# A change to a kernel

A Trainium2 kernel in Tile. Each change is traced through the code before it is run; then its result is given, and at the end why.

## The inputs

From the reference program:

~~~python
D_MODEL = 1024
BATCH = 1
SEQ = 512
DEPTH = 1
SSD_EXPAND = 2
D_INNER = SSD_EXPAND * D_MODEL
SSD_HEAD_DIM = 64
SSD_HEADS = D_INNER // SSD_HEAD_DIM
SSD_GROUPS = 4
SSD_HEADS_PER_GROUP = SSD_HEADS // SSD_GROUPS
D_STATE = 128
D_CONV = 5
SSD_CHUNK = 128
CONV_DIM = D_INNER + 2 * SSD_GROUPS * D_STATE
NORM_EPS = 1e-5
ATTN_HEAD_DIM = 64
DIL_PATTERNS = ((128, 1), (512, 4), (2048, 16))
N_PATTERNS = len(DIL_PATTERNS)
HEADS_PER_PATTERN = 4
ATTN_HEADS = N_PATTERNS * HEADS_PER_PATTERN
ATTN_WIDTH = ATTN_HEADS * ATTN_HEAD_DIM
ATTN_OUT_WIDTH = HEADS_PER_PATTERN * ATTN_HEAD_DIM
D_FF = 4 * D_MODEL
N_BRANCHES = 2
IN_SPLITS = (D_INNER, CONV_DIM, SSD_HEADS, SSD_HEADS, ATTN_WIDTH, ATTN_WIDTH, ATTN_WIDTH, N_BRANCHES * D_MODEL)
IN_COLS = sum(IN_SPLITS)
kernel_name = "hybrid_ssd_dilated_attn_gated_deepnorm"
_drawn_inputs = setup_inputs
def setup_inputs(seed: int = 0) -> dict:
    key = jax.random.key(seed)
    ks = jax.random.split(key, 24)
    beta = (8.0 * DEPTH) ** -0.25
    nrm = lambda k, shape: jax.random.normal(k, shape, dtype=jnp.float32)
    def dt_bias(k):
        dt = jnp.exp(jax.random.uniform(k, (SSD_HEADS,), minval=math.log(1e-3), maxval=math.log(1e-1)))
        return dt + jnp.log(-jnp.expm1(-dt))
    return {
        "x": nrm(ks[0], (BATCH, SEQ, D_MODEL)),
        "w_in": nrm(ks[1], (D_MODEL, IN_COLS)) * D_MODEL ** -0.5,
        "b_gate": 0.02 * nrm(ks[2], (N_BRANCHES * D_MODEL,)),
        "conv_w": nrm(ks[3], (D_CONV, CONV_DIM)) * D_CONV ** -0.5,
        "conv_b": 0.02 * nrm(ks[4], (CONV_DIM,)),
        "dt_bias_f": dt_bias(ks[5]),
        "dt_bias_b": dt_bias(ks[6]),
        "a_log_f": jnp.log(jax.random.uniform(ks[7], (SSD_HEADS,), minval=1.0, maxval=16.0)),
        "a_log_b": jnp.log(jax.random.uniform(ks[8], (SSD_HEADS,), minval=1.0, maxval=16.0)),
        "d_skip": 1.0 + 0.1 * nrm(ks[9], (SSD_HEADS,)),
        "ssd_norm_w": 1.0 + 0.1 * nrm(ks[10], (D_INNER,)),
        "w_proj_ssd": nrm(ks[11], (D_INNER, D_MODEL)) * D_INNER ** -0.5 * beta,
        "w_proj_attn": nrm(ks[12], (ATTN_OUT_WIDTH, D_MODEL)) * ATTN_OUT_WIDTH ** -0.5 * beta,
        "w_out": nrm(ks[13], (D_MODEL, D_MODEL)) * D_MODEL ** -0.5 * beta,
        "ln1_g": 1.0 + 0.1 * nrm(ks[14], (D_MODEL,)),
        "ln1_b": 0.02 * nrm(ks[15], (D_MODEL,)),
        "w_up": nrm(ks[16], (D_MODEL, D_FF)) * D_MODEL ** -0.5 * beta,
        "w_down": nrm(ks[17], (D_FF, D_MODEL)) * D_FF ** -0.5 * beta,
        "ln2_g": 1.0 + 0.1 * nrm(ks[18], (D_MODEL,)),
        "ln2_b": 0.02 * nrm(ks[19], (D_MODEL,)),
    }
def setup_inputs(seed=0):
    import zlib
    import numpy as np
    out = dict(_drawn_inputs(seed))
    spreads = {}
    factors = {'b_gate': 8.0,
     'conv_b': 8.0,
     'd_skip': 6.31,
     'ssd_norm_w': 3.61,
     'ln1_b': 2.86,
     'ln2_b': 2.859}
    for name, (base, spread) in spreads.items():
        noise = np.random.default_rng([zlib.crc32(name.encode()), seed]).standard_normal(out[name].shape)
        drawn = base * np.exp(spread * noise) if base else spread * noise
        out[name] = __import__('jax').numpy.asarray(drawn.astype(out[name].dtype))
    for name, factor in factors.items():
        out[name] = (out[name] * factor).astype(out[name].dtype)
    return out
~~~

## The kernel

This version passes the check below. Parts that the changes do not touch are left out, as marked.

~~~python
import math
from contextlib import ExitStack
import numpy as np
import concourse.bass as bass
import concourse.tile as tile
from concourse import mybir
from concourse._compat import with_exitstack
F32 = mybir.dt.float32
F32R = mybir.dt.float32r
AF = mybir.ActivationFunctionType
ALU = mybir.AluOpType
AX = mybir.AxisListType
P = 128
S = 512
D = 1024
KT = D // P
NCH = S // P
HEADS = 32
GROUPS = 4
HD = 64
EPS = 1e-5
ALPHA = 2.0 ** 0.25
NEG = -1e30
NU = 2
UP_ORDER = [range(8), [4, 5, 6, 7, 0, 1, 2, 3]]
DN_ORDER = [6, 7, 4, 5]
QT = 1.36
CS = 3
WARM = 9
PRIO = 100
TAIL = 4
QT = 1.36
QUOTA = [4, 4, 5, 15]
V_CW, V_CB, V_BG, V_DSK, V_NW = 0, 120, 144, 160, 176
def f32(ap):
    return ap.bitcast(F32)
@with_exitstack
def hybrid_layer_kernel(ctx: ExitStack, tc: tile.TileContext, t: dict, out: bass.AP):
    nc = tc.nc
    act, dve, pool, pe, dma = nc.scalar, nc.vector, nc.gpsimd, nc.tensor, nc.sync
    const = ctx.enter_context(tc.tile_pool(name="const", bufs=1))
    wp = ctx.enter_context(tc.tile_pool(name="wp", bufs=2))
    dram = ctx.enter_context(tc.tile_pool(name="dram", bufs=1, space=bass.MemoryType.DRAM))
    ident = const.tile([P, P], F32, name="ident")
    epsv = const.tile([P, 32], F32, name="epsv")
    pool.memset(epsv[:, 0:1], 4.0 * EPS)
    pool.memset(epsv[:, 1:2], EPS)
    dr_acr = dram.tile([64, S], F32, name="dr_acr")
    dr_ear = dram.tile([64, S], F32, name="dr_ear")
    dr_qk = dram.tile([12, P, S], F32, name="dr_qk")
    dr_v = dram.tile([S, 768], F32, name="dr_v")
    dr_gate = dram.tile([16, P, S], F32, name="dr_gate")
    dr_st = dram.tile([S, 8], F32, name="dr_st")
    dr_w0 = dram.tile([S, 4], F32, name="dr_w0")
    fillers = [("q", j) for j in range(6)] + [("k", j) for j in range(6)] + [("g", j) for j in range(16)]
    def col_tile(kind, j):
        base = {"z": 0, "x": 16, "B": 32, "C": 36, "q": 40, "k": 46, "g": 52}[kind]
        return t["w_in"][base + j]
    class Stream:
        def __init__(self):
            self.srcs, self.raw, self.hl, self.n, self.end = [], {}, {}, 0, None
        def add(self, ap, width=1024, hold=None):
            self.srcs.append((ap, width, hold))
        def load(self, i):
            if i < len(self.srcs) and i not in self.raw and (self.end is None or i < self.end):
                ap, width, hold = self.srcs[i]
                r = wp.tile([P, 1024], F32, name=f"wraw{i}", tag="wraw", bufs=3)
                if i:
                    dma.dma_start(r[:, :width], ap)
                else:
                    act.dma_start(r[:, :512], ap[:, :512])
                    dma.dma_start(r[:, 512:width], ap[:, 512:])
                self.raw[i] = r
        def prep(self, i):
            if i < len(self.srcs) and i not in self.hl and (self.end is None or i < self.end):
# ... lines 76 to 80 left out
                if hold:
                    h = held[hold[0]].tile([P, 1024], F32R, name=f"wh{i}", tag=f"h{hold[1]}", bufs=1)
                    l = held[hold[0]].tile([P, 1024], F32R, name=f"wl{i}", tag=f"l{hold[1]}", bufs=1)
                else:
                    h = wp.tile([P, 1024], F32R, name=f"wh{i}", tag="wh", bufs=2)
                    l = wp.tile([P, 1024], F32R, name=f"wl{i}", tag="wl", bufs=2)
                with tc.high_priority(PRIO):
# ... lines 88 to 90 left out
                    else:
# ... lines 92 to 94 left out
                        dve.tensor_sub(l[:, 512:width], r[:, 512:width], f32(h[:, 512:width]))
                self.hl[i] = (h, l)
        def get(self, ahead=1):
            i = self.n
            self.n += 1
            self.prep(i)
            for j in range(i, i + 4):
                self.load(j)
            for j in range(i + 1, i + 1 + ahead):
                self.prep(j)
            return self.hl.pop(i)
    held = {}
    ws = Stream()
    def quarters(ps, wh, wl, rs, late="w", first=True, last=True):
        sl = lambda w, k: w[:, k * P:(k + 1) * P]
        hh = [(sl(wh, k), rh) for k, (rh, rl) in enumerate(rs)]
        hl = [(sl(wh, k), rl) for k, (rh, rl) in enumerate(rs)]
        lh = [(sl(wl, k), rh) for k, (rh, rl) in enumerate(rs)]
        a, b = (hl, lh) if late == "w" else (lh, hl)
        seq = [p for pair in zip(hh, a) for p in pair] + b
        for n, (l, r) in enumerate(seq):
# ... lines 116 to 120 left out
    def mm3(ps, ls, rs, first=True, last=True, check=True):
        n = len(ls)
        for i, ((lh, ll), (rh, rl)) in enumerate(zip(ls, rs)):
            pe.matmul(ps, lh, rh, start=(first and i == 0), stop=False, skip_group_check=not check)
            pe.matmul(ps, lh, rl, start=False, stop=False, skip_group_check=not check)
            ins = pe.matmul(ps, ll, rh, start=False, stop=(last and i == n - 1), skip_group_check=not check)
        return ins
    edge = ctx.enter_context(tc.tile_pool(name="edge", bufs=1, side="right"))
    edge.tile([P, 56], F32, name="edge")
    yp_ctx = ExitStack()
    yp = yp_ctx.enter_context(tc.tile_pool(name="yp", bufs=1, side="right"))
    ys = [yp.tile([P, S], F32, name=f"y{j}", tag="y", bufs=17) for j in range(16)]
    ps_ctx = ExitStack()
    psp = ps_ctx.enter_context(tc.tile_pool(name="psp", bufs=2, space=bass.MemoryType.PSUM))
    def ps_tile(tag, name, bufs):
        return psp.tile([P, 512], F32, name=name, tag=tag, bufs=bufs)
    pa = ExitStack()
    cp = pa.enter_context(tc.tile_pool(name="cp", bufs=1))
    tri = cp.tile([P, 5, P], F32, name="tri")
    vec = cp.tile([P, 192], F32, name="vec")
    dtv = cp.tile([P, P], F32, name="dtv")
    t_le, t_ge, t_gt, t_lt, ones = (tri[:, i, :] for i in range(5))
    xp = pa.enter_context(tc.tile_pool(name="xp", bufs=1))
    sp = pa.enter_context(tc.tile_pool(name="sp", bufs=2))
# ... lines 145 to 167 left out
    xh = [xp.tile([P, S], F32R, name=f"xh{k}") for k in range(KT)]
    xl = [xp.tile([P, S], F32R, name=f"xl{k}") for k in range(KT)]
    xs_hl = list(zip(xh, xl))
    warm = sp.tile([P, S], mybir.dt.bfloat16, name="warm", tag="sq", bufs=2)
# ... lines 172 to 176 left out
    for k in range(KT):
        xr.append(sp.tile([P, S], F32, name=f"xr{k}", tag="x", bufs=8))
# ... lines 179 to 189 left out
    def split_x(k):
        if k < KT:
            with tc.high_priority(PRIO):
                for cs in ((slice(0, S),) if k else (slice(0, 256), slice(256, S))):
                    act.copy(xh[k][:, cs], xr[k][:, cs])
                dve.tensor_sub(xl[k], xr[k], f32(xh[k]))
    dve.tensor_scalar(vec[:, V_CW:V_DSK], vec[:, V_CW:V_DSK], 0.5, None, op0=ALU.mult)
    tok = cp.tile([P, NCH, P], F32, name="tok")
    acr = cp.tile([P, NCH, 64], F32, name="acr")
    wdec = cp.tile([P, NCH, 64], F32, name="wdec")
    etot = cp.tile([P, NCH, 64], F32, name="etot")
    def v_dt_stage():
# ... lines 202 to 207 left out
        for k in range(KT):
            wh, wl = ws.get()
            split_x(k + 2)
            for i in range(NCH):
# ... lines 212 to 220 left out
        na = sp.tile([P, 64], F32, name="na", tag="acc", bufs=2)
        act.activation(na, dtv[:, 64:128], AF.Exp)
        dve.tensor_scalar(na, na, -1.0, None, op0=ALU.mult)
        tl = lambda n: sp.tile([P, NCH, 64], F32, name="dt" + n, tag=n, bufs={"G1": 4, "U": 2, "sq": 2}.get(n, 1))
        xb, e, w1, d1 = tl("G1"), tl("G2"), tl("U"), tl("sq")
        for i in range(NCH):
            dve.tensor_add(xb[:, i, :], pd[i][:, 256:320], dtv[:, 0:64])
            vs = sp.tile([P, 2, S], F32, name=f"vs{i}", tag="be", bufs=2).rearrange("p a s -> p (a s)")
# ... lines 229 to 241 left out
    def cumsum_stage():
# ... lines 243 to 260 left out
        rows = sp.tile([64, S], F32, name="rows", tag="xw", bufs=1)
        act.copy(rows, pr[:64, :])
        dma.dma_start(dr_acr, rows)
        erows = sp.tile([64, S], F32, name="erows", tag="xwh", bufs=2)
# ... lines 265 to 267 left out
    def conv_silu(ps, ci, dst):
        w = lambda k: vec[:, V_CW + ci * 5 + k:V_CW + ci * 5 + k + 1]
        acc = sp.tile([P, S], F32, name=f"acc{ci}", tag="acc", bufs=2)
        act.activation(acc, ps, AF.Identity, bias=vec[:, V_CB + ci:V_CB + ci + 1], scale=w(2))
        for k, (o0, o1, i0, i1) in ((0, (2, S, 0, S - 2)), (1, (1, S, 0, S - 1)), (3, (0, S - 1, 1, S)), (4, (0, S - 2, 2, S))):
            dve.scalar_tensor_tensor(acc[:, o0:o1], ps[:, i0:i1], w(k), acc[:, o0:o1], op0=ALU.mult, op1=ALU.add)
        act.activation(dst, acc, AF.Tanh)
        dve.scalar_tensor_tensor(dst, dst, 1.0, acc, op0=ALU.add, op1=ALU.mult)
    def tile_task(kind, j):
        wh, wl = ws.get()
        ps = ps_tile("mm", f"ps_{kind}{j}", 3)
        yield from quarters(ps, wh, wl, xs_hl)
        evict(kind, j, ps)
        yield QT
    def evict(kind, j, ps):
        if kind == "x":
            dst = sp.tile([P, S], F32, name=f"x{j}", tag="x", bufs=8)
            conv_silu(ps, j, dst)
            fm["x", j] = dst
        elif kind in "BC":
            dst = sp.tile([P, S], F32, name=f"{kind}{j}", tag=kind, bufs=2)
# ... lines 289 to 294 left out
        elif kind == "g":
            st = xp.tile([P, S], F32, name=f"g{j}", tag="stage", bufs=2)
            act.activation(st, ps, AF.Tanh, scale=0.5, bias=vec[:, V_BG + j:V_BG + j + 1])
            dma.dma_start(dr_gate[j], st)
        else:
            st = xp.tile([P, S], F32, name=f"{kind}{j}", tag="stage", bufs=2)
# ... lines 301 to 307 left out
    def bg(seq):
        for k, j in seq:
            yield from tile_task(k, j)
    ch = lambda c: slice(c * P, (c + 1) * P)
    h3 = lambda ap: ap.rearrange("p (h d) -> p h d", h=8)
    tail = {}
    def norm(g):
        ps = ps_tile("tp", f"ps_ms{g}", 3)
        pe.matmul(ps, ones, tail[g], start=True, stop=True)
        rr = sp.tile([P, S], F32, name=f"rr{g}", tag="sq", bufs=2)
        act.activation(rr, ps, AF.Ln, bias=epsv[:, 0:1], scale=1.0 / 512.0)
        act.activation(rr, rr, AF.Exp, scale=-0.5)
        for j in range(4 * g, 4 * g + 4):
            dve.scalar_tensor_tensor(ys[j], ys[j], vec[:, V_NW + j:V_NW + j + 1], rr, op0=ALU.mult, op1=ALU.mult)
    def y_out(ys_):
        pys = []
        for n, (g, pr, xt, ms, sqs) in enumerate(ys_):
            py = ps_tile(*(("y", f"ps_y{4 * g + pr}", 2) if n < 2 else ("tp", f"ps_y{4 * g + pr}", 3)))
            for c in range(NCH):
                for hh in range(2):
                    hs = slice((pr * 2 + hh) * HD, (pr * 2 + hh + 1) * HD)
                    pe.matmul(py[hh * HD:(hh + 1) * HD, ch(c)], xt[c][:, hs], ms[hh][:, ch(c)], start=True, stop=True)
            pys.append(py)
        for (g, pr, xt, ms, sqs), py in zip(ys_, pys):
            j = 4 * g + pr
            dve.tensor_add(fm["x", j], fm["x", j], py)
    def gate(ys_):
        for g, pr, xt, ms, sqs in ys_:
            j = 4 * g + pr
            dve.tensor_mul(ys[j], ys[j], fm["x", j])
            sq = sp.tile([P, S], F32, name=f"sq{j}", tag="sq", bufs=2)
            act.activation(sq, ys[j], AF.Square)
            if pr:
                pool.tensor_add(sq, sq, sqs[-1])
            sqs.append(sq)
            tail[g] = sq
    late = [None]
    rows_of, be_of = {}, {}
    def load_rows(h):
        if h < HEADS:
            for d in range(2):
                rows_of[h, d] = sp.tile([P, S], F32, name=f"bc{h}_{d}", tag="bc", bufs=4)
                dma.dma_start(rows_of[h, d], dr_acr[d * 32 + h:d * 32 + h + 1, :].to_broadcast([P, S]))
    def load_be(j):
        if j < 16:
            be_of[j] = sp.tile([P, 2, S], F32, name=f"be{j}", tag="be", bufs=2)
            for hh in range(2):
                dma.dma_start(be_of[j][hh * HD:(hh + 1) * HD], dr_ear.rearrange("(d h) s -> h d s", d=2)[2 * j + hh:2 * j + hh + 1].to_broadcast([HD, 2, S]))
    def ssd(g):
        xs = [fm["x", 4 * g + j] for j in range(4)]
        B, C = fm["B", g], fm["C", g]
# ... lines 359 to 361 left out
        bth = sp.tile([P, S], F32R, name=f"bth{g}", tag="bth", bufs=1)
        btl = sp.tile([P, S], F32R, name=f"btl{g}", tag="btl", bufs=1)
# ... lines 364 to 369 left out
        for i, m in enumerate((t_le, t_ge)):
            cbm = sp.tile([P, NCH, P], F32, name=f"cb{i}_{g}", tag=f"cb{i}", bufs=1)
# ... lines 372 to 378 left out
        for c in range(NCH):
# ... lines 380 to 382 left out
            xtok = sp.tile([P, S], F32, name=f"xt{g}_{c}", tag="xt", bufs=4)
# ... lines 384 to 390 left out
        def weigh(i, d, c):
            hs = slice(d * 32 + g * 8, d * 32 + g * 8 + 8)
            xw = sp.tile([P, S], F32, name=f"xw{g}_{d}_{c}", tag="xw", bufs=1)
            dve.tensor_mul(h3(xw), h3(xt[c]), bc(wdec[:, c, hs]))
            xwh = sp.tile([P, S], F32R, name=f"xwh{g}_{d}_{c}", tag="xwh", bufs=2)
            xwl = sp.tile([P, S], F32R, name=f"xwl{g}_{d}_{c}", tag="xwl", bufs=2)
            ins = act.copy(xwh, xw)
            dve.tensor_sub(xwl, xw, f32(xwh))
            xws.append((xwh, xwl))
            return ins
        weigh(*steps[0])
        ready = late[0]
        for n, (i, d, c) in enumerate(steps):
# ... lines 404 to 410 left out
            pv = sp.tile([P, S], F32, name=f"pv{g}_{d}_{nx}", tag="pv", bufs=6)
# ... lines 412 to 422 left out
        def head(pr, hh):
            h = g * 8 + pr * 2 + hh
            bf, bb = rows_of.pop((h, 0)), rows_of.pop((h, 1))
            U = sp.tile([P, S], F32, name=f"U{h}", tag="U", bufs=2)
            tag, bufs = (("G1", 4), ("G1", 4), ("xwh", 2), ("xwl", 2))[pr]
            G1 = sp.tile([P, S], F32, name=f"G1_{h}", tag=tag, bufs=bufs)
# ... lines 429 to 439 left out
            else:
                G2 = sp.tile([P, S], F32, name=f"G2_{h}", tag="G2", bufs=1)
# ... lines 442 to 524 left out
    mx = mp.enter_context(tc.tile_pool(name="mx", bufs=1, reuse_waits="tile"))
    mixa = [mx.tile([P, S], F32, name=f"mixa{d}", tag="mix", bufs=9) for d in range(8)]
    mixl = []
    ath = [mx.tile([P, S], F32R, name=f"ath{i}") for i in range(2)]
    atl = [mx.tile([P, S], F32R, name=f"atl{i}") for i in range(2)]
    yhp = yp_ctx.enter_context(tc.tile_pool(name="yhp", bufs=1, side="right", reuse_waits="tile"))
    gp = yp_ctx.enter_context(tc.tile_pool(name="gp", bufs=2, side="right", reuse_waits="tile"))
    yh = [yhp.tile([P, S], F32R, name=f"yh{j}") for j in range(16)]
    yl = []
    for j in range(16):
        yl.append(yp.tile([P, S], F32R, name=f"yl{j}", tag="y", bufs=17))
# ... lines 536 to 539 left out
    ap = at_ctx.enter_context(tc.tile_pool(name="ap", bufs=1, reuse_waits="tile"))
    aq = at_ctx.enter_context(tc.tile_pool(name="aq", bufs=1, side="right", reuse_waits="tile"))
    def attention():
        vc = ap.tile([P, 4, 512], F32, name="vc")
        acs = [ap.tile([P, S], F32, name=f"ac{i}", tag="vf", bufs=2) for i in range(2)]
        v0 = ap.tile([P, 5, 256], F32, name="v0")
        qk, pt0 = {}, {}
        def tile_qk(n):
            qk[n] = [(ap if n % 2 else aq).tile([P, S], F32, name=f"{x}{n}", tag=f"{x}{n % 2}", bufs=1) for x in "qk"]
        def load_qk(n):
            dma.dma_start(qk[n][0], dr_qk[n])
            dma.dma_start(qk[n][1], dr_qk[6 + n])
        def tile_pt0(n):
            pt0[n // 4, n % 4] = ap.tile([P, 256], F32, name=f"pt0_{n // 4}{n % 4}")
# ... lines 554 to 558 left out
        b12 = ap.tile([P, 8, P], F32, name="b12")
        ptc = {(gg, jj): ap.tile([P, 4, P], F32, name=f"pt{gg}_{jj}") for gg in range(2) for jj in range(4)}
        tts = [ap.tile([P, 4, P], F32, name=f"tt{n}", tag="tt", bufs=3) for n in range(3)]
        st0 = ap.tile([P, NCH, 2, 4], F32, name="st0")
        stc = ap.tile([P, 2, 2, 4, 4], F32, name="stc")
        nm0 = ap.tile([P, NCH, 4], F32, name="nm0")
        nmc = ap.tile([P, 2, 4, 4], F32, name="nmc")
        s0 = ap.tile([P, 4, 2, 4], F32, name="s0")
        mxx = ap.tile([P, 4, 4], F32, name="mxx")
        wg = ap.tile([P, 3, 4, 4], F32, name="wg")
        td = ap.tile([P, 3, 4, 4], F32, name="td")
        w0 = ap.tile([P, NCH, 4], F32, name="w0")
        b0 = aq.tile([P, 4, 256], F32, name="b0")
# ... lines 572 to 574 left out
        load_qk(1)
        dma.dma_start(b12, t["bias12"])
        kr = [(max(0, P * b - 64), min(S, P * b + 192)) for b in range(NCH)]
        yield 4.0
        def pair_tiles(n, name):
            tag, bufs = (("tp", 3), ("y", 2))[n]
            return [ps_tile(tag, f"{name}_{hh}", bufs) for hh in range(2)]
# ... lines 582 to 610 left out
        for gg in range(2):
            for i in range(2):
# ... lines 613 to 622 left out
                for hh in range(2):
                    jj = i * 2 + hh
                    pt = ptc[gg, jj]
                    dve.tensor_add(pt, pss[hh].rearrange("p (r k) -> p r k", r=4), b12[:, gg * 4 + jj:gg * 4 + jj + 1, :].to_broadcast([P, 4, P]))
                    ms = stc[:, gg, 0, :, jj]
                    dve.reduce_max(ms, pt, axis=AX.X)
# ... lines 629 to 653 left out
        def tt_tile(name):
            nt[0] += 1
            n = nt[0] % 7
            if n < 4:
                return (aq, ap)[n // 2].tile([P, 4, P], F32, name=name, tag=("q0", "k0", "q1", "k1")[n], bufs=1)
            return ap.tile([P, 4, P], F32, name=name, tag="tt", bufs=3)
        def class_t(i, hh, gg):
            jj = 2 * i + hh
            pt = ptc[gg, jj]
            dve.tensor_mul(pt, pt, wg[:, 1 + gg, :, jj].unsqueeze(2).to_broadcast([P, 4, P]))
            ps = ps_tile("tp", f"ps_pt{gg}_{jj}", 3)
            for r in range(4):
                pe.transpose(ps[:, r * P:(r + 1) * P], pt[:, r, :], ident)
            tt = tt_tile(f"tt{gg}_{jj}")
            act.copy(tt.rearrange("p r q -> p (r q)"), ps)
            return tt
        def class_v(i, ptt):
            pcl[i] = ps_tile("y", f"ps_ac{i}", 2)
            for r in range(4):
                for gg in range(2):
                    for hh in range(2):
                        v = vc[:, r, (gg * 2 + i) * P + hh * HD:(gg * 2 + i) * P + (hh + 1) * HD]
                        pe.matmul(pcl[i][hh * HD:(hh + 1) * HD, r * P:(r + 1) * P], v, ptt[hh, gg][:, r, :], start=(gg == 0), stop=(gg == 1))
# ... lines 677 to 693 left out
        def near_v(i, b, tt):
            if b == 0:
                pn[i] = ps_tile("y", f"ps_an{i}", 2)
            for q, (c0, c1, ck) in enumerate(cuts[b]):
                for hh in range(2):
                    pr = slice(hh * HD, (hh + 1) * HD)
                    n = c1 - c0
                    pe.matmul(pn[i][pr, b * P:(b + 1) * P], v0[:n, ck, (2 * i + hh) * HD:(2 * i + hh + 1) * HD], tt[:n, q * 2 + hh, :], start=(q == 0), stop=(q == 1))
            if b == NCH - 1:
                merge(i)
        def merge(i):
            ac = acs[i]
            act.copy(ac.rearrange("p (i r) -> p i r", r=4), pcl[i].rearrange("p (r i) -> p i r", r=4))
            dve.tensor_add(ac, ac, pn[i])
            act.copy(ath[i], ac)
            dve.tensor_sub(atl[i], ac, f32(ath[i]))
        todo = []
        def later():
            while todo:
                todo.pop(0)()
# ... lines 714 to 729 left out
    def proj_a(d, i):
        wh, wl = ws.get()
        if i == 0:
            ps_a[d] = ps_tile("mm", f"ps_pa{d}", 3)
        ps = ps_a[d]
        yield from quarters(ps, wh, wl, y_hl[i * 8:i * 8 + 8], "y" if d == 0 else "w", i == 0, i == 1)
        if i == 1:
            ga = gp.tile([P, S], F32, name=f"ga{d}", tag="ga", bufs=3)
            dma.dma_start(ga, dr_gate[d])
            dve.scalar_tensor_tensor(mixa[d], ga, 1.0, ps, op0=ALU.add, op1=ALU.mult)
        yield QT
    def proj_b(d):
        wh, wl = wb[d // 4]
        o = (d % 4) * 2
        gb = gp.tile([P, S], F32, name=f"gb{d}", tag="ga", bufs=3)
        dma.dma_start(gb, dr_gate[8 + d])
        ps = ps_tile("tp", f"ps_pb{d}", 3)
        mm3(ps, [(wh[:, (o + k) * P:(o + k + 1) * P], wl[:, (o + k) * P:(o + k + 1) * P]) for k in range(2)], list(zip(ath, atl)))
        dve.scalar_tensor_tensor(gb, gb, 1.0, ps, op0=ALU.add, op1=ALU.mult)
        dve.tensor_add(gb, gb, mixa[d])
        mixl.append(mx.tile([P, S], F32R, name=f"mixl{d}", tag="mix", bufs=9))
        act.copy(mixh[d], gb)
        dve.tensor_sub(mixl[d], gb, f32(mixh[d]))
    def proj_bg(order):
        for d, i in order:
            yield from proj_a(d, i)
    with tc.manual_schedule(engines={mybir.EngineType.PE}):
        run(attention(), proj_bg(a_order[:12]), 73.0, 48 * QT)
    at_ctx.close()
    mh = mp.enter_context(tc.tile_pool(name="mh", bufs=1, reuse_waits="tile"))
    mixh = [mh.tile([P, S], F32R, name=f"mixh{d}") for d in range(8)]
    held["wo"] = mp.enter_context(tc.tile_pool(name="wop", bufs=1, reuse_waits="tile"))
    wb_ctx = ExitStack()
    held["wb"] = wb_ctx.enter_context(tc.tile_pool(name="wbp", bufs=1, reuse_waits="tile"))
    wb = [ws.get() for _ in range(2)]
    wo, wu = [], []
    for d, i, bs in ((6, 0, (0, 1)), (6, 1, (2, 3)), (7, 0, (4, 5)), (7, 1, (6, 7))):
        for _ in proj_a(d, i):
            pass
        wo.append(ws.get())
        for q in bs:
            proj_b(q)
    wb_ctx.close()
    yp_ctx.close()
    ps_ctx.close()
    lp = ctx.enter_context(tc.tile_pool(name="lp", bufs=1, side="right", reuse_waits="tile"))
    h1 = [lp.tile([P, D], F32, name=f"h1_{i}") for i in range(4)]
    st2 = [lp.tile([P, 3, 6], F32, name=f"st2_{i}") for i in range(4)]
    ht_ctx = ExitStack()
    hp = ht_ctx.enter_context(tc.tile_pool(name="hp", bufs=1, side="right", reuse_waits="tile"))
    ht = hp.tile([P, 2, KT, S], F32R, name="ht")
    hth, htl = ht[:, 0], ht[:, 1]
    hf_ctx = ExitStack()
    hf = hf_ctx.enter_context(tc.tile_pool(name="hf", bufs=1, side="right", reuse_waits="tile")).tile([P, KT, S], F32, name="hf")
    def load_ln(pool_, i):
        g = pool_.tile([P, 2, D], F32, name=f"ln{i}")
        dma.dma_start(g, t["ln"][2 * i:2 * i + 2].rearrange("(o a) d -> o a d", o=1).to_broadcast([P, 2, D]))
        return g
    def layer_norm(r, g, eps, tag):
        st = lp.tile([P, 2, 6], F32, name=f"st{tag}", tag="bst", bufs=2)
        mv = lp.tile([P, 32], F32, name=f"mv{tag}", tag="bmv", bufs=2)
        for i in range(2):
            dve.bn_stats(st[:, i, :], r[:, i * 512:(i + 1) * 512])
        dve.bn_aggr(mv[:, 0:2], st)
        act.activation(mv[:, 1:2], mv[:, 1:2], AF.Sqrt, bias=epsv[:, eps:eps + 1])
        dve.reciprocal(mv[:, 1:2], mv[:, 1:2])
        dve.scalar_tensor_tensor(r, r, mv[:, 0:1], g[:, 0, :], op0=ALU.subtract, op1=ALU.mult)
        dve.scalar_tensor_tensor(r, r, mv[:, 1:2], g[:, 1, :], op0=ALU.mult, op1=ALU.add)
    for b in range(NU, 4):
        ws.add(t["w_up"][b])
    ws.end = len(ws.srcs)
    for c in range(2):
        for i in DN_ORDER:
            ws.add(t["w_dn"][1, c, i], hold=("dn", i) if c else None)
    pw = ctx.enter_context(tc.tile_pool(name="pw", bufs=1, space=bass.MemoryType.PSUM, reuse_waits="tile"))
    def bank(n, name):
        return pw.tile([P, 512], F32, name=name, tag=f"b{n}", bufs=1)
    pso_b = [(6, 7), (5, 2), (3, 4), (0, 1)]
    pso_t = [bank(n, f"ps_o{n}") for n in range(8)]
    pso = [[pso_t[n] for n in b] for b in pso_b]
    def out_mm(i, k, wh, wl):
        ts_ = slice(i * P, (i + 1) * P)
        for c in range(2):
            cs = slice(c * 512, (c + 1) * 512)
            mm3(pso[i][c], [(mixh[k][:, ts_], mixl[k][:, ts_])], [(wh[:, cs], wl[:, cs])], first=(k == 0), last=(k == KT - 1))
    wu_ctx = ExitStack()
    held["wu"] = wu_ctx.enter_context(tc.tile_pool(name="wu", bufs=1, side="right", reuse_waits="tile"))
    for k in range(4):
        w = ws.get(2)
        if 0 < k <= NU:
            wu.append(ws.get(1))
        for i in range(4):
            out_mm(i, k, *w)
        if k == 0:
            g1 = load_ln(held["wu"], 0)
        dma.dma_start(h1[k], t["x"][k * P:(k + 1) * P, :])
    def out_tail(i):
        for k in range(4):
            out_mm(i, 4 + k, *wo[k])
            if i == 3 and k == 1:
                h1_transpose(1)
        for c in range(2):
            cs = slice(c * 512, (c + 1) * 512)
            dve.scalar_tensor_tensor(h1[i][:, cs], h1[i][:, cs], 2.0 * ALPHA, pso[i][c], op0=ALU.mult, op1=ALU.add)
        layer_norm(h1[i], g1, 0, f"a{i}")
    def h1_transpose(i):
        ts_ = slice(i * P, (i + 1) * P)
        for q in range(2):
            ps = bank(pso_b[i][q], f"ps_ht{i}{q}")
            for k in range(4):
                pe.transpose(ps[:, k * P:(k + 1) * P], h1[i][:, (q * 4 + k) * P:(q * 4 + k + 1) * P], ident)
            hs = hth[:, q * 4:q * 4 + 4, ts_]
            p3 = ps.rearrange("p (k s) -> p k s", k=4)
            act.copy(hs, p3)
            dve.tensor_sub(htl[:, q * 4:q * 4 + 4, ts_], p3, f32(hs))
            act.copy(hf[:, q * 4:q * 4 + 4, ts_], p3)
    ht_hl = [(hth[:, k, :], htl[:, k, :]) for k in range(KT)]
    pre = []
    def up_mm(ps, wh, wl, ts_):
        for _ in quarters(ps[:, ts_], wh, wl, [(h[:, ts_], l[:, ts_]) for h, l in ht_hl], "h"):
            pass
    def up_first(i):
        pre.append(bank((6, 7, 5, 2)[i], f"ps_u0_{i}"))
        up_mm(pre[i], *wu[i], slice(0, 256))
    out_tail(0)
    out_tail(1)
    out_tail(2)
    h1_transpose(0)
    out_tail(3)
    up_first(0)
    h1_transpose(2)
    up_first(1)
    h1_transpose(3)
    mp.close()
    fp = ctx.enter_context(tc.tile_pool(name="fp", bufs=1, reuse_waits="tile"))
    r2 = {}
    def up_block(ch, b):
        if b % 4 == 0:
            r2[ch, b // 4] = fp.tile([P, 4, S], F32, name=f"r{ch}_{b // 4}", tag=f"r{b // 4}", bufs=1 + b // 4)
        if ch == 0 and b < NU:
            ps = pre[b]
            up_mm(ps, *wu[b], slice(256, 512))
        else:
            ps = bank((0, 1)[b % 2], f"ps_u{ch}_{b}")
            up_mm(ps, *ws.get(), slice(0, 512))
        r = r2[ch, b // 4][:, b % 4, :]
        act.activation(r, ps, AF.Relu)
        act.activation(r, r, AF.Square)
    for b in range(NU):
        up_block(0, b)
    wu_ctx.close()
    LO, HI = slice(0, 256), slice(256, 512)
    mov = {"A11": (ht, 0, LO), "A12": (ht, 4, LO), "A22": (ht, 4, HI), "S3": (ht, 0, HI)}
    def act_split(name, src):
        if name == "S3":
            d = ht[:, :, 0:4, HI]
        else:
            d = fp.tile([P, 2, 4, 256], F32R, name=name)
            mov[name] = (d, 0, slice(0, 256))
        act.copy(d[:, 0], src)
        dve.tensor_sub(d[:, 1], src, f32(d[:, 0]))
    def act_sums():
        a11, a12, a21, a22 = hf[:, 0:4, LO], hf[:, 4:8, LO], hf[:, 0:4, HI], hf[:, 4:8, HI]
        dve.tensor_sub(a22, a21, a22)
        act_split("S1", a22)
        dve.tensor_sub(a21, a11, a21)
        dve.tensor_sub(a11, a22, a11)
        act_split("S2", a11)
        dve.tensor_add(a12, a12, a11)
        act_split("S4", a12)
        return a21
    PAIRS = [(0, 4), (0, 6)] + [(ch, b) for ch in range(1, 4) for b in (4, 6, 0, 2)]
    raw_w, op_w = {}, {}
    xw_ = {}
    def pair_load(n, j):
        if n < len(PAIRS):
            ch, b = PAIRS[n]
            raw_w[n, j] = wp.tile([P, 1024], F32, name=f"pr{n}_{j}", tag="wraw", bufs=3)
            dma.dma_start(raw_w[n, j], t["w_up"][ch * 8 + b + j])
    slot_n = [2]
    def slot(name):
        s_ = slot_n[0] % 3
        slot_n[0] += 1
        if s_ < 2:
            return [wp.tile([P, 1024], F32R, name=f"{name}{x}", tag=f"w{x}", bufs=2) for x in "hl"]
        return [fp.tile([P, 1024], F32R, name=f"{name}{x}", tag=f"x{x}", bufs=1) for x in "hl"]
    def wsplit(h, l, src):
        act.copy(h, src)
        dve.tensor_sub(l, src, f32(h))
    K0, K1 = slice(0, 512), slice(512, 1024)
    def pair_prep(n, e):
        if n >= len(PAIRS):
            return
        r0, r1 = raw_w[n, 0], raw_w.get((n, 1))
        if e == 0:
            h, l = slot(f"pa{n}")
            wsplit(h, l, r0)
            op_w[n, "B11"], op_w[n, "B21"] = (h, l, K0), (h, l, K1)
        elif e == 1:
            h, l = slot(f"pb{n}")
            dve.tensor_add(r0[:, K0], r0[:, K0], r1[:, K0])
            act.copy(h[:, K0], r0[:, K0])
            dve.tensor_add(r1[:, K0], r1[:, K0], r1[:, K1])
            dve.tensor_sub(l[:, K0], r0[:, K0], f32(h[:, K0]))
            dve.tensor_add(r0[:, K0], r0[:, K0], r1[:, K1])
            act.copy(h[:, K1], r0[:, K0])
            dve.tensor_add(r0[:, K1], r0[:, K1], r0[:, K0])
            dve.tensor_sub(l[:, K1], r0[:, K0], f32(h[:, K1]))
            op_w[n, "T1"], op_w[n, "T2"] = (h, l, K0), (h, l, K1)
        elif e == 2:
            h, l = slot(f"pc{n}")
            wsplit(h, l, r1)
            op_w[n, "T3"], op_w[n, "B22"] = (h, l, K0), (h, l, K1)
            pair_load(n + 1, 1)
        else:
            h, l = slot(f"pd{n}")
            wsplit(h[:, K0], l[:, K0], r0[:, K1])
            op_w[n, "T4"] = (h, l, K0)
            pair_load(n + 2, 0)
    def qmul(ps, a, n, w, first):
        src, k0, cs = mov[a]
        h, l, ws_ = op_w.pop((n, w))
        seq = [(h, x, k) for k in range(4) for x in range(2)] + [(l, 0, k) for k in range(4)]
        for i, (w_, x, k) in enumerate(seq):
            wk = slice(ws_.start + k * P, ws_.start + (k + 1) * P)
            pe.matmul(ps[:, LO], w_[:, wk], src[:, x, k0 + k, cs], start=(first and i == 0), stop=(i == 11), skip_group_check=not first)
    px = {}
    def half(n, f, cs):
        ch, b = PAIRS[n]
        b += f
        return r2[ch, b // 4][:, b % 4, cs]
    def temp(name):
        return fp.tile([P, 256], F32, name=name, tag=name[:2], bufs=1)
    def relu2(r):
        act.activation(r, r, AF.Relu)
        act.activation(r, r, AF.Square)
    def up_seg(n, seg):
        if not 0 <= n < len(PAIRS):
            return
        ch, b = PAIRS[n]
        if seg == 0:
            if b % 4 == 0:
                r2[ch, b // 4] = fp.tile([P, 4, S], F32, name=f"r{ch}_{b // 4}", tag=f"r{b // 4}", bufs=1 + b // 4)
            px[n] = [bank((6, 7)[n % 2], f"ps_x{n}"), None, None]
            x = px[n][0]
            qmul(x, "A11", n, "B11", True)
            px[n][1] = y = bank(5, f"ps_y{n}")
            qmul(y, "A12", n, "B21", True)
            v1 = temp(f"v1_{n}")
            act.copy(v1, x[:, LO])
            dve.tensor_add(half(n, 0, LO), y[:, LO], v1)
            act.activation(half(n, 0, LO), half(n, 0, LO), AF.Relu)
        elif seg == 1:
            px[n][2] = z = bank(2, f"ps_z{n}")
            x = px[n][0]
            qmul(z, "S1", n, "T1", True)
            qmul(x, "S2", n, "T2", False)
            v5, v2 = temp(f"v5_{n}"), temp(f"v2_{n}")
            act.copy(v5, z[:, LO])
            act.activation(v2, x[:, LO], AF.Copy, scale=-1.0)
            px[n] += [v5, v2]
        elif seg == 2:
            x, _, z, v5, v2 = px[n]
            if ch:
                qmul(x, "S3", n, "T3", False)
            qmul(z, "S4", n, "B22", False)
            if not ch:
                qmul(x, "S3", n, "T3", False)
            dve.scalar_tensor_tensor(half(n, 1, HI), x[:, LO], -1.0, v5, op0=ALU.mult, op1=ALU.add)
            dve.tensor_add(half(n, 1, LO), z[:, LO], v2)
            relu2(half(n, 1, slice(0, S)))
        else:
            x = px.pop(n)[0]
            qmul(x, "A22", n, "T4", False)
            act.activation(half(n, 0, HI), x[:, LO], AF.Relu)
            act.activation(half(n, 0, slice(0, S)), half(n, 0, slice(0, S)), AF.Square)
    wq_ctx = ExitStack()
    quarter = {}
    SLOTS = [dict(B11=0, B12=1, B22=2, B21=3), dict(B11=2, B12=1, B21=0, B22=3), dict(B11=3, B12=1, B21=2, B22=0)]
    def load_quarter(ch, name):
        if ch < 3:
            half_, c = int(name[1]) - 1, int(name[2]) - 1
            q = qp.tile([P, 2, 1024], F32, name=f"wq{ch}_{name}", tag=f"wq{SLOTS[ch][name]}", bufs=1)
            for j in range(2):
                dma.dma_start(q[:, j, :], t["w_dn"][ch // 2, c, (ch % 2) * 4 + half_ * 2 + j])
            quarter[ch, name] = q
    SEQ = [1, 5, 6, 3, 7, 2, 4]
    def acts(ch):
        return r2[ch, 0][:, :, LO], r2[ch, 1][:, :, LO], r2[ch, 0][:, :, HI], r2[ch, 1][:, :, HI]
    def operands(ch, p):
        a11, a12, a21, a22 = acts(ch)
        b11, b12, b21, b22 = [quarter[ch, x] for x in ("B11", "B12", "B21", "B22")]
        return {1: (a11, b11), 5: (a21, b11), 6: (a21, b11), 3: (a21, b22), 7: (a11, b12), 2: (a12, b21), 4: (a22, b11)}[p]
    def sums(ch, p):
        a11, a12, a21, a22 = acts(ch)
        b11, b12, b21, b22 = [quarter[ch, x] for x in ("B11", "B12", "B21", "B22")]
        if p == 1:
            pool.dma_start(b11, b12, accum_op=ALU.add)
            dve.tensor_sub(a21, a21, a22)
        elif p == 5:
            pool.dma_start(b11, b22, accum_op=ALU.add)
            pool.dma_start(b12, b22, accum_op=ALU.add)
            dve.tensor_sub(a21, a21, a11)
        elif p == 6:
            pool.dma_start(b11, b21, accum_op=ALU.add)
            dve.scalar_tensor_tensor(a11, a21, -1.0, a22, op0=ALU.mult, op1=ALU.subtract)
            dve.tensor_add(a21, a12, a21)
        load = {3: "B11", 7: "B12", 2: "B22", 4: "B21"}.get(p)
        if load:
            load_quarter(ch + 1, load)
    def split(ch, p):
        a, w = operands(ch, p)
        ah = fp.tile([P, 4, 256], F32R, name=f"ah{ch}{p}", tag="ah", bufs=2)
        al = fp.tile([P, 4, 256], F32R, name=f"al{ch}{p}", tag="al", bufs=2)
        act.copy(ah, a)
        dve.tensor_sub(al, a, f32(ah))
        wc = []
        for j in range(2):
            h = qp.tile([P, 1024], F32R, name=f"ch{ch}{p}{j}", tag="ch", bufs=2)
            l = qp.tile([P, 1024], F32R, name=f"cl{ch}{p}{j}", tag="cl", bufs=2)
            act.copy(h, w[:, j, :])
            dve.tensor_sub(l, w[:, j, :], f32(h))
            wc.append((h, l))
        return ah, al, wc
    def prepare(ch, n):
        if n == 7:
            ch, n = ch + 1, 0
        if ch == 3:
            return None
        ops = split(ch, SEQ[n])
        sums(ch, SEQ[n])
        return ops
    BANKS = {"X": (0, 1), "Z": (3, 4)}
    chain = {}
    OUTS = {1: ("X", (0, 0, 1)), 5: ("Z", (1, 1, 1)), 6: ("X", (0, 1, -1)), 3: ("Z", (0, 1, 1)), 7: ("X", (1, 1, -1)), 2: ("Z", (0, 0, 1)), 4: ("X", (1, 0, 1))}
    touched = set()
    def product(ch, p, ops):
        ah, al, wc = ops
        name, (rows, c, sign) = OUTS[p]
        first = p in (1, 5, 2)
        if first:
            chain[name] = [bank(n, f"ps_p{name}{ch}{p}_{n}") for n in BANKS[name]]
        pss = chain[name]
        for j in range(2):
            for q in range(2):
                ts_ = slice(q * P, (q + 1) * P)
                for kk in range(2):
                    ws_ = slice(kk * 512, kk * 512 + 512)
                    k = 2 * j + kk
                    mm3(pss[q], [(ah[:, k, ts_], al[:, k, ts_])], [(wc[j][0][:, ws_], wc[j][1][:, ws_])], first=(first and k == 0), last=(k == 3), check=first)
            if j == 0:
                yield
        op = ALU.add if sign > 0 else ALU.subtract
        for q, ps in enumerate(pss):
            h = h1[rows * 2 + q][:, c * 512:(c + 1) * 512]
            if (rows, c, q) in touched:
                dve.tensor_tensor(h, h, ps, op=op)
            else:
                touched.add((rows, c, q))
                dve.scalar_tensor_tensor(h, h, ALPHA, ps, op0=ALU.mult, op1=op)
    for b in range(NU, 4):
        up_block(0, b)
        if b == 2:
            s3 = act_sums()
            pair_load(0, 0)
            pair_load(0, 1)
    pair_load(1, 0)
    pair_prep(0, 0)
    pair_prep(0, 1)
    act_split("S3", s3)
    hf_ctx.close()
    qp = wq_ctx.enter_context(tc.tile_pool(name="qp", bufs=1, side="right", reuse_waits="tile"))
    load_quarter(0, "B11")
    load_quarter(0, "B12")
    with tc.manual_schedule(engines={mybir.EngineType.PE}):
        up_seg(0, 0)
        pair_prep(0, 2)
        up_seg(0, 1)
        pair_prep(0, 3)
        pair_prep(1, 0)
        up_seg(0, 2)
        up_seg(1, 0)
        pair_prep(1, 1)
        up_seg(0, 3)
        load_quarter(0, "B22")
        load_quarter(0, "B21")
        pair_prep(1, 2)
        up_seg(1, 1)
        pair_prep(1, 3)
        ops = split(0, SEQ[0])
        pair_prep(2, 0)
        up_seg(1, 2)
        up_seg(2, 0)
        pair_prep(2, 1)
        up_seg(1, 3)
        sums(0, SEQ[0])
    def down_next(c, n):
        return product(c, SEQ[n], ops)
    with tc.manual_schedule(engines={mybir.EngineType.PE}):
        for c in range(3):
            for q in range(4):
                n = c * 4 + q + 2
                if q:
                    up_seg(n - 1, 3)
                if n > 2:
                    up_seg(n, 0)
                pair_prep(n, 2)
                if q == 0:
                    up_seg(n, 1)
                    pair_prep(n, 3)
                pr = product(c, SEQ[2 * q], ops)
                next(pr)
                if q:
                    up_seg(n, 1)
                    pair_prep(n, 3)
                for _ in pr:
                    pass
                if q < 3:
                    ops = prepare(c, 2 * q + 1)
                pair_prep(n + 1, 0)
                up_seg(n, 2)
                if q < 3:
                    for _ in product(c, SEQ[2 * q + 1], ops):
                        pass
                    ops = prepare(c, 2 * q + 2)
                else:
                    if c == 2:
                        ws.end = None
                        ws.prep(ws.n)
                        ws.load(ws.n + 1)
                        ws.load(ws.n + 2)
                    up_seg(n, 3)
                    ops = prepare(c, 7)
                pair_prep(n + 1, 1)
    wq_ctx.close()
    ht_ctx.close()
    dn = held["dn"] = ctx.enter_context(tc.tile_pool(name="dn", bufs=1, side="right", reuse_waits="tile"))
    g2 = load_ln(dn, 1)
    ff = {}
    def split_pair(n):
        i = DN_ORDER[n] - 4
        src = r2[3, i // 2][:, (i % 2) * 2:(i % 2) * 2 + 2, :]
        if n % 2:
            fh = fp.tile([P, 2, S], F32R, name=f"fh{n}", tag="ah", bufs=2)
            fl = fp.tile([P, 2, S], F32R, name=f"fl{n}", tag="al", bufs=2)
        else:
            hl = fp.tile([P, 4, S], F32R, name=f"fhl{n}", tag="r1", bufs=2)
            fh, fl = hl[:, 0:2, :], hl[:, 2:4, :]
        act.copy(fh, src)
        dve.tensor_sub(fl, src, f32(fh))
        ff[n] = (fh, fl)
    def ln_half(i, c, mv):
        cs = slice(c * 512, (c + 1) * 512)
        dve.scalar_tensor_tensor(h1[i][:, cs], h1[i][:, cs], mv[:, 0:1], g2[:, 0, cs], op0=ALU.subtract, op1=ALU.mult)
        dve.scalar_tensor_tensor(h1[i][:, cs], h1[i][:, cs], mv[:, 1:2], g2[:, 1, cs], op0=ALU.mult, op1=ALU.add)
        dma.dma_start(out[i * P:(i + 1) * P, cs], h1[i][:, cs])
    def down_mm(ps, i, n, w, q, width):
        ts_ = slice(i * P, (i + 1) * P)
        for kk in range(2):
            ws_ = slice(kk * 512 + q * width, kk * 512 + (q + 1) * width)
            mm3(ps[:, :width], [(ff[n][0][:, kk, ts_], ff[n][1][:, kk, ts_])], [(w[0][:, ws_], w[1][:, ws_])], first=(n == 0 and kk == 0), last=(n == 3 and kk == 1))
    def add_out(ps, i, col, width, slot):
        hs = slice(col, col + width)
        dve.tensor_add(h1[i][:, hs], h1[i][:, hs], ps[:, :width])
        dve.bn_stats(st2[i][:, slot, :], h1[i][:, hs])
    for n in range(4):
        split_pair(n)
    pss = [bank(n, f"ps_d0_{n}") for n in (3, 4, 5, 2)]
    for n in range(4):
        w = ws.get()
        for i in range(4):
            down_mm(pss[i], i, n, w, 0, 512)
    wt = [ws.get() for _ in range(4)]
    for i in range(4):
        add_out(pss[i], i, 0, 512, 0)
    for i in range(4):
        parts = 2 if i == 3 else 1
        for q in range(parts):
            ps = bank((0, 1, 6, 7, 3)[i + q], f"ps_d1_{i}{q}")
            for n in range(4):
                down_mm(ps, i, n, wt[n], q, 512 // parts)
            add_out(ps, i, 512 + q * 256, 512 // parts, 1 + q)
        mv = lp.tile([P, 32], F32, name=f"mvb{i}", tag="bmv", bufs=2)
        dve.bn_aggr(mv[:, 0:2], st2[i][:, :1 + parts, :])
        act.activation(mv[:, 1:2], mv[:, 1:2], AF.Sqrt, bias=epsv[:, 1:2])
        dve.reciprocal(mv[:, 1:2], mv[:, 1:2])
        ln_half(i, 0, mv)
        ln_half(i, 1, mv)
def _constants():
    i = np.arange(P)
    le = (i[:, None] <= i[None, :]).astype(np.float32)
    ge, gt, lt = le.T, 1.0 - le, 1.0 - le.T
    tri = np.stack([np.eye(P), le, ge, gt, lt, np.ones((P, P))], axis=1).astype(np.float32)
    slopes = (2.0 ** (-8.0 * np.arange(1, 13) / 12)).astype(np.float32)
    d0 = np.abs(np.arange(256)[None, :] - 64 - i[:, None])
    b0 = np.where(d0[:, None, :] <= 64, -slopes[None, :4, None] * d0[:, None, :].astype(np.float32), NEG)
    dc = np.abs(i[:, None] - i[None, :])
    b1 = np.where(dc[:, None, :] <= 64, -slopes[None, 4:8, None] * (4 * dc)[:, None, :].astype(np.float32), NEG)
    ok2 = (i[:, None] % 4 == i[None, :] % 4)[:, None, :]
    b2 = np.where(ok2, -slopes[None, 8:12, None] * (4 * dc)[:, None, :].astype(np.float32), NEG)
    return tri, b0.astype(np.float32), np.concatenate([b1, b2], axis=1).astype(np.float32)
def _layout(a):
    c = np.ascontiguousarray
    def cols(w):
        k, n = w.shape
        return c(w.reshape(k // P, P, n // P, P).transpose(2, 1, 0, 3)).reshape(n // P, P, k)
    x = a["x"][0]
    w = a["w_in"]
    o = {}
    o["x"] = c(x)
    o["xT"] = c(x.T.reshape(KT, P, S).transpose(1, 0, 2))
    o["w_in"] = cols(np.concatenate([w[:, :5120], w[:, 5184:6720], w[:, 7488:]], axis=1))
    o["w_vd"] = c(np.concatenate([w[:, 6976:7488], w[:, 6720:6976], w[:, 5120:5184]], axis=1)).reshape(KT, P, 832)
    pp = lambda v: v.reshape(-1, P).T
    cw = a["conv_w"].T.reshape(24, P, 5).transpose(1, 0, 2).reshape(P, 120)
    dsk = np.repeat(a["d_skip"], HD)
    o["vec"] = c(np.concatenate([cw, pp(a["conv_b"]), pp(a["b_gate"]), pp(dsk), pp(a["ssd_norm_w"])], axis=1))
    o["dtv"] = c(np.concatenate([a["dt_bias_f"], a["dt_bias_b"], a["a_log_f"], a["a_log_b"]])).reshape(1, P)
    o["w_ps"] = c(cols(a["w_proj_ssd"]).reshape(8, P, 2, D).transpose(0, 2, 1, 3))
    o["w_pa"] = c(cols(a["w_proj_attn"]).reshape(2, 4, P, 256).transpose(0, 2, 1, 3)).reshape(2, P, 1024)
    o["w_out"] = c(a["w_out"].reshape(KT, P, D))
    o["w_up"] = cols(a["w_up"])
    o["w_dn"] = c(a["w_down"].reshape(2, 8, 2, P, 2, 512).transpose(0, 4, 1, 3, 2, 5)).reshape(2, 2, 8, P, 1024)
    o["ln"] = c(np.stack([a["ln1_g"], a["ln1_b"], a["ln2_g"], a["ln2_b"]]))
    o["tri"], o["bias0"], o["bias12"] = _constants()
    return o
def kernel(**inputs):
    import concourse.bacc as _bacc
    from concourse.bass_utils import run_bass_kernel_spmd as _run
    nc = _bacc.Bacc("TRN2", target_bir_lowering=False, num_devices=1)
    arrays, aps = {}, {}
    for name, a in _layout({k: np.asarray(v) for k, v in inputs.items()}).items():
        arrays[f"in_{name}_dram"] = a
        aps[name] = nc.dram_tensor(f"in_{name}_dram", a.shape, mybir.dt.from_np(a.dtype), kind="ExternalInput").ap()
    out = nc.dram_tensor("out_0_dram", (S, D), F32, kind="ExternalOutput").ap()
    with tile.TileContext(nc) as tc:
        hybrid_layer_kernel(tc, aps, out)
    r = _run(nc, [arrays], core_ids=[0])
    return np.asarray(r.results[0]["out_0_dram"]).reshape(1, S, D)
~~~

## The check

Each version is built for the chip and then run in the instruction-level simulator with its race detector on. The run must end, and the outputs must be finite and agree with the reference within bounds. A version can fail by a data race, a semaphore race, a deadlock, NaN or inf, wrong values, a read of memory that it has not written, or a refusal by the build. The simulator fills memory that was never written with NaN and refuses most reads of bytes that still belong to an earlier tile. Tile gives a tile its slot at its first write; tiles of one tag take their slots in the order in which the code first writes them, while other ready work may be reordered; a deadlock over slots is found when the kernel is built.

## Change 1, to the kernel above

~~~diff
--- before.py
+++ after.py
@@ -907,7 +907,13 @@
             raw_w[n, j] = wp.tile([P, 1024], F32, name=f"pr{n}_{j}", tag="wraw", bufs=3)
             dma.dma_start(raw_w[n, j], t["w_up"][ch * 8 + b + j])
     slot_n = [2]
+    LENT = {"pc0": 1, "pa2": 2, "pb2": 3}
     def slot(name):
+        if name in LENT:
+            both = qp.tile([P, 2, 1024], F32R, name=name, tag=f"wq{LENT[name]}", bufs=1)
+            return both[:, 0, :], both[:, 1, :]
+        if name in ("pa1", "pb1"):
+            return [qp.tile([P, 1024], F32R, name=f"{name}{x}", tag=f"c{x}", bufs=2) for x in "hl"]
         s_ = slot_n[0] % 3
         slot_n[0] += 1
         if s_ < 2:
@@ -1018,11 +1024,11 @@
         return r2[ch, 0][:, :, LO], r2[ch, 1][:, :, LO], r2[ch, 0][:, :, HI], r2[ch, 1][:, :, HI]
     def operands(ch, p):
         a11, a12, a21, a22 = acts(ch)
-        b11, b12, b21, b22 = [quarter[ch, x] for x in ("B11", "B12", "B21", "B22")]
+        b11, b12, b21, b22 = [quarter.get((ch, x)) for x in ("B11", "B12", "B21", "B22")]
         return {1: (a11, b11), 5: (a21, b11), 6: (a21, b11), 3: (a21, b22), 7: (a11, b12), 2: (a12, b21), 4: (a22, b11)}[p]
     def sums(ch, p):
         a11, a12, a21, a22 = acts(ch)
-        b11, b12, b21, b22 = [quarter[ch, x] for x in ("B11", "B12", "B21", "B22")]
+        b11, b12, b21, b22 = [quarter.get((ch, x)) for x in ("B11", "B12", "B21", "B22")]
         if p == 1:
             pool.dma_start(b11, b12, accum_op=ALU.add)
             dve.tensor_sub(a21, a21, a22)
@@ -1100,7 +1106,6 @@
     hf_ctx.close()
     qp = wq_ctx.enter_context(tc.tile_pool(name="qp", bufs=1, side="right", reuse_waits="tile"))
     load_quarter(0, "B11")
-    load_quarter(0, "B12")
     with tc.manual_schedule(engines={mybir.EngineType.PE}):
         up_seg(0, 0)
         pair_prep(0, 2)
@@ -1110,9 +1115,8 @@
         up_seg(0, 2)
         up_seg(1, 0)
         pair_prep(1, 1)
+        load_quarter(0, "B12")
         up_seg(0, 3)
-        load_quarter(0, "B22")
-        load_quarter(0, "B21")
         pair_prep(1, 2)
         up_seg(1, 1)
         pair_prep(1, 3)
@@ -1120,6 +1124,7 @@
         pair_prep(2, 0)
         up_seg(1, 2)
         up_seg(2, 0)
+        load_quarter(0, "B22")
         pair_prep(2, 1)
         up_seg(1, 3)
         sums(0, SEQ[0])
@@ -1136,6 +1141,8 @@
                 pair_prep(n, 2)
                 if q == 0:
                     up_seg(n, 1)
+                    if c == 0:
+                        load_quarter(0, "B21")
                     pair_prep(n, 3)
                 pr = product(c, SEQ[2 * q], ops)
                 next(pr)
~~~

### Trace

1. The hunks, in order.
- `slot`: `pc0`, `pa2`, `pb2` become one `qp` tile [P, 2, 1024] F32R in tags wq1, wq2, wq3 (bufs 1). `pa1`, `pb1` become h/l tiles in `qp` tags `ch`, `cl` (bufs 2). These five names return before `slot_n` advances.
- `operands`, `sums`: `quarter.get` returns None for a quarter not yet loaded.
- `load_quarter(0, "B12")` (wq1) moves to after `pair_prep(1, 1)`.
- `load_quarter(0, "B22")` (wq2) moves to after `up_seg(2, 0)`.
- `load_quarter(0, "B21")` (wq3) moves into the loop at c = 0, q = 0, after `up_seg(2, 1)`.

2. Names and space. `qp` is bound before the first call that uses it: `pair_prep(0, 0)` and `(0, 1)` take `pa0`, `pb0`, which do not touch `qp`. A lent tile is 2 × 1024 × 4 = 8192 bytes, the same as the F32 quarter of that tag. The ch/cl tiles keep shape, dtype and bufs 2. No tag grows. The same tag already mixes F32 and F32R in `"y"` and `"r1"`. The writers are `act.copy` and DVE ops into SBUF F32R; the readers on PE are matmul stationary slices on 128 partitions. Those operands are legal.

3. The rotation. `s_` runs 2, 0, 1 over the remaining names: pa0 = x, pb0 = w, pd0 = w, pc1 = x, pd1 = w, pc2 = w, pd2 = x, pa3 = w, pb3 = w, pc3 = x, pd3 = w. In the old code the k-th call got x when k % 3 = 0; pc2 was k = 10 (w), pd2 11 (w), pa3 12 (x). With five calls removed, pc2 is k = 5, pd2 6, pa3 7. The phase from pc2 on is therefore shifted by one. Is every slot's previous holder read before the new tile's readers are queued on PE?

4. For w: sequence x, wA, wB, x, wA, wB. So there tile k waits on tile k − 3 whatever the phase. In the steady loop each pair uses four calls, so pc(n) waits on pd(n−1), pd(n) on pa(n), pa(n+1) on pb(n), pb(n+1) on pc(n). This relation is the same as before the change, so the shift alters only which tag is used. In the loop, `up_seg(n - 1, 3)` precedes `pair_prep(n, 2)`; `up_seg(n, 0)` precedes `pair_prep(n, 3)`; `up_seg(n, 1)` precedes `pair_prep(n + 1, 0)`; `up_seg(n, 2)` precedes `pair_prep(n + 1, 1)`. Each release comes earlier in code order.

5. The first calls by hand. pd0 takes a w slot left by the stream. pc1 (x) waits on pa0, read in `up_seg(0, 0)`. pd1 waits on pb0, read in `up_seg(0, 1)`. pc2 waits on pd0, read in `up_seg(0, 3)`. pd2 waits on pc1, read in `up_seg(1, 2)`. pa3 waits on pd1, read in `up_seg(1, 3)`. pb3 waits on pc2, read in `up_seg(2, 2)`, which precedes `pair_prep(3, 1)`. All backward in code order.

6. The tail. Fourteen pairs exist with indices 0 to 9 only: `PAIRS` has 2 + 12 = 14 entries, so indices run 0 to 13, and n = c·4 + q + 2 ends at 13. There are 56 − 5 = 51 rotated calls, k = 0 to 50. pd13 is k = 50 (w), pc13 k = 49 (w), pb13 k = 48 (x). In the old code pd13 was k = 55 (w), pc13 54 (x), pb13 53 (w). At c = 2, q = 3, `ws.prep(ws.n)` takes a wh/wl slot after `up_seg(13, 2)` and before `up_seg(13, 3)`. The w holders are now pc13 and pd13. pc13 is read in `up_seg(13, 2)`, already issued, so a slot frees. pd13 stays until `up_seg(13, 3)`. No cycle. Part of `prep` is left out; its printed lines show the tags.

7. Tag wq1. `pc0` is written in `pair_prep(0, 2)`: `wsplit(h, l, r1)` fills both halves. It is read by `qmul` for B22 and T3 in `up_seg(0, 2)`. `load_quarter(0, "B12")` follows in code. The first reader of B12 is `pool.dma_start(b11, b12, ...)` in `sums(0, 1)`, after the load. The load sits on the sync queue and waits for PE's `up_seg(0, 2)`, which needs pc0 and raw (0, 1), loaded earlier. Behind it stand later loads and the output stores. Closed.

8. Tag wq2. `pa2` is fully written in `pair_prep(2, 0)` from raw (2, 0), loaded in `pair_prep(0, 3)`. It is read in `up_seg(2, 0)` as B11 and B21 of the pair. `load_quarter(0, "B22")` follows directly. Quarter B22 is first used in `sums(0, 5)` through `prepare(0, 1)`, later.

9. Tag wq3. `pb2` is written in `pair_prep(2, 1)`: h[K0], l[K0], h[K1], l[K1], all four parts. It is read in `up_seg(2, 1)` (T1, T2) at c = 0, q = 0, and `load_quarter(0, "B21")` follows. Quarter B21 is first used in `sums(0, 6)` through `prepare(0, 2)`, and in product 2. h and l now share one tile.

10. None values. `split(0, 1)` runs with B11, B12 loaded; `operands` builds tuples holding None and selects `(a11, b11)`. `sums(0, 1)` uses b11 and b12 only, with b21 None and unused. From `prepare(0, 1)` on all four exist. For later ch: B11 loads at p = 3, B12 at 7, B22 at 2, B21 at 4. `prepare(c, 7)` calls `split(ch + 1, 1)` after all four, in `SLOTS` untouched.

11. Tags ch/cl, two slots each. Order of first writes: pa1, pb1, ch010, ch011. pa1 is read in `up_seg(1, 0)`, pb1 in `up_seg(1, 1)`. `ops = split(0, SEQ[0])` comes after `up_seg(1, 1)`, so both holders' readers precede it on PE, and neither needs anything ACT or DVE does after `split`. `qp` opens over the space of `hf`, closed by `hf_ctx.close()`; with `reuse_waits="tile"` on `qp`, the lent writes that land on `hf`'s bytes are ordered behind `act_split("S3", s3)`. That read precedes `pair_prep(0, 2)` in code order and needs none of the lent tiles, so no cycle arises.

12. Tag wraw and PSUM. The `pair_load` calls and `bank` calls keep their places. `load_quarter(0, "B22")` on sync now precedes `pair_load(3, 1)`; it waits on `up_seg(2, 0)`, which needs no later load. `load_quarter(0, "B21")` precedes `pair_load(4, 0)` and waits on `up_seg(2, 1)`, whose raws (2, 0), (2, 1) were issued before. No values change: every operand is computed from the same sources.

13. Weighing. No unwritten read, no space growth and no slot cycle turned up. The riskiest new access is the DMA of quarter B21 into wq3, held by `pb2`; it is closed by `up_seg(n, 1)` standing directly before `load_quarter(0, "B21")`, with bufs 1 release tracking. Next is the shifted rotation at `ws.prep(ws.n)`, closed by `up_seg(n, 2)`. The residual risk is a slot deadlock from reordering on engines other than PE. The version should pass.

Verdict before the run: it passes the check (chance of passing: 85 in 100).

### Result

The version passed the check. It also gave the right result on a Trainium2 chip.

## Why change 1 passed

A near version deadlocked:

~~~text
DeadlockException: Deadlock detected!
Tile pa2_6839 (needed by I-6840, InstTensorCopy from kernel.py::923) is waiting for a slot of tag 'wq2' of pool 'qp' (bufs=1); all of that tag's slots are held by wq0_B22_6780.
Tile pr3_1_6933 (needed by I-6934, InstDMACopy from kernel.py::908) is waiting for a slot of tag 'wraw' of pool 'wp' (bufs=3); all of that tag's slots are held by pr2_0_6689, pr2_1_6790, pr3_0_6825.
Tile wq1_B12_7294 (needed by I-7295, InstDMACopy from kernel.py::1020) is waiting for a slot of tag 'wq1' of pool 'qp' (bufs=1); all of that tag's slots are held by wq0_B12_6763.
[cut]
~~~

From that version to this one:

~~~diff
--- before.py
+++ after.py
@@ -1025,9 +1025,9 @@
     def operands(ch, p):
         a11, a12, a21, a22 = acts(ch)
-        b11, b12, b21, b22 = [quarter[ch, x] for x in ("B11", "B12", "B21", "B22")]
+        b11, b12, b21, b22 = [quarter.get((ch, x)) for x in ("B11", "B12", "B21", "B22")]
         return {1: (a11, b11), 5: (a21, b11), 6: (a21, b11), 3: (a21, b22), 7: (a11, b12), 2: (a12, b21), 4: (a22, b11)}[p]
     def sums(ch, p):
         a11, a12, a21, a22 = acts(ch)
-        b11, b12, b21, b22 = [quarter[ch, x] for x in ("B11", "B12", "B21", "B22")]
+        b11, b12, b21, b22 = [quarter.get((ch, x)) for x in ("B11", "B12", "B21", "B22")]
         if p == 1:
             pool.dma_start(b11, b12, accum_op=ALU.add)
@@ -1118,6 +1118,4 @@
         load_quarter(0, "B12")
         up_seg(0, 3)
-        load_quarter(0, "B22")
-        load_quarter(0, "B21")
         pair_prep(1, 2)
         up_seg(1, 1)
@@ -1127,4 +1125,5 @@
         up_seg(1, 2)
         up_seg(2, 0)
+        load_quarter(0, "B22")
         pair_prep(2, 1)
         up_seg(1, 3)
@@ -1143,4 +1142,6 @@
                 if q == 0:
                     up_seg(n, 1)
+                    if c == 0:
+                        load_quarter(0, "B21")
                     pair_prep(n, 3)
                 pr = product(c, SEQ[2 * q], ops)
~~~

The most exposed place was the lent single-slot tags of `qp`. The check states the rule and the message shows it: tiles of one tag are first written in code order, and with `bufs=1` a tile gets the slot only after every reader of the previous holder has finished.

`LENT` puts `pa2` in `wq2`, the tag of quarter B22 of `SLOTS[0]`. In this version `load_quarter(0, "B22")` stands after `up_seg(2, 0)`, the only matmul reader of `pa2`, so the holders follow each other forward.

The near version loaded B22 before `pair_prep(2, 0)`. `wq0_B22_6780` therefore held `wq2` while `pa2_6839` waited for it. B22 is read in `sums(0, 5)` and `split(0, 3)`. Both depend on `ch`/`cl` slots freed by `product` matmuls, which the manual PE order places after `up_seg(2, 1)`; that call adds to the PSUM tile begun in `up_seg(2, 0)`, which needs `pa2`. The other two waits follow from this cycle. `pr2_0_6689` is read by the stalled write of `pa2`. `pr2_1_6790` is read by the add in `pair_prep(2, 1)` that overwrites part of `pr2_0_6689` and must wait for that write. `pr3_0_6825` has readers in `pair_prep(3, 1)` that need `pr3_1_6933` itself. So `pr3_1_6933` finds no `wraw` slot. `wq0_B12_6763` has readers behind the same stall.

`pb2` and B21 share `wq3` in the same way, and `load_quarter(0, "B21")` after `up_seg(n, 1)` keeps them in order. The printed part of the message does not name that pair, and no run that moves B22 alone is shown.

The trace in hindsight. Step 8 decided it: `load_quarter(0, "B22")` follows `up_seg(2, 0)`, which is the order the near version lacked. Steps 7 and 9 applied the same test to `wq1` and `wq3`. Step 13 ranked `wq3` riskiest, while the message names `wq2`.

Step 6 has one false phrase, "indices 0 to 9 only". `PAIRS` has 2 + 12 = 14 entries, indices 0 to 13, as the rest of that sentence says. The rotation counts (51 calls, pd13 at k = 50) hold.

Step 6 rested on the partly left-out `prep`. Step 11 guessed at the placement of `qp` and the meaning of `reuse_waits="tile"`. The pass settles step 13's doubt about a slot deadlock from reordering.

To carry over. When a change lends a `bufs=1` tag to a temporary tile, list that tag's tiles in order of first write. Check that each holder's last reader comes, in the fixed engine order, before anything that needs the next holder.
